# A change to a kernel

A Trainium2 kernel in Tile. Each change is traced through the code before it is run; then its result is given, and at the end why.

## The inputs

From the reference program:

~~~python
D_MODEL = 1024
BATCH = 1
SEQ = 2048
DEPTH = 1
GRID_W = 64
N_HEADS = 8
N_KV_HEADS = 2
HEAD_DIM = 64
GQA_GROUP = N_HEADS // N_KV_HEADS
ATTN_WIDTH = N_HEADS * HEAD_DIM
KV_WIDTH = N_KV_HEADS * HEAD_DIM
LRU_WIDTH = D_MODEL - ATTN_WIDTH
LRU_BLOCKS = 8
LRU_BLOCK = LRU_WIDTH // LRU_BLOCKS
LRU_C = 8.0
LRU_CONV_W = 4
D_FF = 3 * D_MODEL
FFN_CONV_W = 3
Q_BLOCK = 128
ROPE_THETA = 10000.0
EPS = 1e-6
IN_WIDTH = ATTN_WIDTH + 2 * KV_WIDTH + 2 * LRU_WIDTH
kernel_name = "hymba_attn_rglru_convffn_encoder"
_drawn_inputs = setup_inputs
def setup_inputs(seed: int = 0) -> dict:
    key = jax.random.key(seed)
    ks = jax.random.split(key, 32)
    f32 = jnp.float32
    def nrm(k, shape, scale):
        return jax.random.normal(k, shape, f32) * scale
    def gain(k, shape):
        return 1.0 + 0.02 * jax.random.normal(k, shape, f32)
    def lam_init(k):
        u = jax.random.uniform(k, (DEPTH, LRU_WIDTH), f32, 0.9, 0.999)
        a = u ** (1.0 / LRU_C)
        return jnp.log(a) - jnp.log1p(-a)
    L = DEPTH
    return {
        "x": jax.random.normal(ks[0], (BATCH, SEQ, D_MODEL), f32),
        "norm1_g": gain(ks[1], (L, D_MODEL)),
        "w_in": nrm(ks[2], (L, D_MODEL, IN_WIDTH), D_MODEL ** -0.5),
        "q_norm_g": gain(ks[3], (L, HEAD_DIM)),
        "k_norm_g": gain(ks[4], (L, HEAD_DIM)),
        "lru_conv_w": nrm(ks[5], (L, LRU_CONV_W, LRU_WIDTH), LRU_CONV_W ** -0.5),
        "lru_conv_b": nrm(ks[6], (L, LRU_WIDTH), 0.01),
        "wa_f": nrm(ks[7], (L, LRU_BLOCKS, LRU_BLOCK, LRU_BLOCK), LRU_BLOCK ** -0.5),
        "ba_f": nrm(ks[8], (L, LRU_BLOCKS, LRU_BLOCK), 0.01),
        "wx_f": nrm(ks[9], (L, LRU_BLOCKS, LRU_BLOCK, LRU_BLOCK), LRU_BLOCK ** -0.5),
        "bx_f": nrm(ks[10], (L, LRU_BLOCKS, LRU_BLOCK), 0.01),
        "lam_f": lam_init(ks[11]),
        "wa_b": nrm(ks[12], (L, LRU_BLOCKS, LRU_BLOCK, LRU_BLOCK), LRU_BLOCK ** -0.5),
        "ba_b": nrm(ks[13], (L, LRU_BLOCKS, LRU_BLOCK), 0.01),
        "wx_b": nrm(ks[14], (L, LRU_BLOCKS, LRU_BLOCK, LRU_BLOCK), LRU_BLOCK ** -0.5),
        "bx_b": nrm(ks[15], (L, LRU_BLOCKS, LRU_BLOCK), 0.01),
        "lam_b": lam_init(ks[16]),
        "w_out": nrm(ks[17], (L, D_MODEL, D_MODEL), D_MODEL ** -0.5),
        "norm2_g": gain(ks[18], (L, D_MODEL)),
        "w_up": nrm(ks[19], (L, D_MODEL, 2 * D_FF), D_MODEL ** -0.5),
        "up_conv_w": nrm(ks[20], (L, FFN_CONV_W, 2 * D_FF), FFN_CONV_W ** -0.5),
        "up_conv_b": nrm(ks[21], (L, 2 * D_FF), 0.01),
        "w_down": nrm(ks[22], (L, D_FF, D_MODEL), D_FF ** -0.5),
        "final_g": gain(ks[23], (D_MODEL,)),
    }
def setup_inputs(seed=0):
    import zlib
    import numpy as np
    out = dict(_drawn_inputs(seed))
    spreads = {}
    factors = {'norm1_g': 4.126,
     'q_norm_g': 8.0,
     'k_norm_g': 8.0,
     'ba_f': 43.027,
     'bx_f': 40.27,
     'ba_b': 47.772,
     'bx_b': 43.629,
     'norm2_g': 11.763,
     'up_conv_b': 22.38,
     'final_g': 8.447}
    for name, (base, spread) in spreads.items():
        noise = np.random.default_rng([zlib.crc32(name.encode()), seed]).standard_normal(out[name].shape)
        drawn = base * np.exp(spread * noise) if base else spread * noise
        out[name] = __import__('jax').numpy.asarray(drawn.astype(out[name].dtype))
    for name, factor in factors.items():
        out[name] = (out[name] * factor).astype(out[name].dtype)
    return out
~~~

## The kernel

This version passes the check below. Parts that the changes do not touch are left out, as marked.

~~~python
import math
from contextlib import ExitStack
import numpy as np
import concourse.bass as bass
import concourse.tile as tile
from concourse import mybir
from concourse._compat import with_exitstack
F32 = mybir.dt.float32
F32R = mybir.dt.float32r
BF16 = mybir.dt.bfloat16
I32 = mybir.dt.int32
AF = mybir.ActivationFunctionType
# ... lines 13 to 16 left out
S = 2048
D = 1024
KT = 8
NB = 4
# ... lines 21 to 23 left out
CT = 4
FT = 24
EPS = 1e-6
NU = NB * H
# ... lines 28 to 31 left out
def advance(g, n):
    for _ in range(n):
        next(g, None)
def tail_part(g, n):
    for _ in range(n):
        next(g, None)
        yield
def chain(*gens):
    for g in gens:
        yield from g
def run_all(*streams):
    live = [[g, 0, n] for g, n in streams if g is not None]
    while live:
        live.sort(key=lambda s: (s[1] + 1) / s[2])
        s = live[0]
        try:
            next(s[0])
# ... lines 49 to 51 left out
def weave(main, n, *sides):
    done = [0] * len(sides)
    for i in range(n):
        next(main, None)
        for j, (g, c, a, z) in enumerate(sides):
            due = min(c, max(0, -(-c * (i + 1 - a) // (z - a))))
            advance(g, due - done[j])
            done[j] = max(due, done[j])
    for _ in main:
        pass
@with_exitstack
def block_kernel(ctx, tc, x, g1, wqkv, wxy, qkg, rope, cw, cb, wg, bg, lam, w_out, g2,
                 w_up, ucw, ucb, w_down, gf, ident, out):
    nc = tc.nc
    ACT, DVE, POOL, PE, SP = nc.scalar, nc.vector, nc.gpsimd, nc.tensor, nc.sync
    def dma(out, in_, eng=SP):
# ... lines 68 to 73 stand in the diff
    lru_d = [dram.tile([128, 4, S], F32, name=f"lru_d{ct}") for ct in range(CT)]
    o_d = [dram.tile([4, 128, 512], F32, name=f"o_d{c}") for c in range(NB)]
    sig_d = dram.tile([NB * 4, 2, 512], F32, name="sig_d")
    rin_d = dram.tile([NB * 4, 2, 512], F32, name="rin_d")
    last_d = dram.tile([2, 192, 512], F32, name="last_d")
    mx_d = [dram.tile([1, 512], F32R, name=f"mx_d{i}") for i in range(2)]
    x1_d = [dram.tile([4, 128, D], F32, name=f"x1_d{c}") for c in range(NB)]
    h2_d = [dram.tile([128, KT, 512], F32, name=f"h2_d{c}") for c in range(NB)]
    t_d = [dram.tile([128, 4, 512], F32, name=f"t_d{k}") for k in range(4)]
    g_d = [dram.tile([128, S], F32, name=f"g_d{f}") for f in range(FT)]
    def rsqrt(pool, ss, n, scale, tag):
# ... lines 85 to 90 left out
        for _ in range(3):
# ... lines 92 to 106 left out
    def split(hi, lo, src, e_hi, e_lo):
        if e_hi is ACT:
            ACT.activation(out=hi, in_=src, func=AF.Copy)
        elif e_hi is POOL:
            POOL.tensor_scalar(hi, src, 1.0, 1.0, ALU.mult, ALU.mult)
        else:
            DVE.tensor_copy(hi, src)
        e_lo.tensor_tensor(out=lo, in0=src, in1=f32(hi), op=ALU.subtract)
    def transposed_split(ps_pool, src, g, dst, on_dve):
        for k in range(KT):
# ... lines 117 to 119 left out
            hi, lo, done = dst(k)
            if k not in on_dve:
                ACT.activation(out=hi, in_=tp, func=AF.Copy, scale=g[:, k:k + 1])
            else:
                DVE.tensor_scalar(hi, tp, g[:, k:k + 1], None, ALU.mult)
            DVE.scalar_tensor_tensor(out=lo, in0=tp, scalar=g[:, k:k + 1], in1=f32(hi), op0=ALU.mult, op1=ALU.subtract)
            if done:
                done()
            yield
    with tc.manual_schedule():
        idn = const.tile([128, 128], F32, name="idn")
        g1_s = const.tile([128, KT], F32, name="g1_s")
        g2_s = const.tile([128, KT], F32, name="g2_s")
        eps_s = const.tile([128, 1], F32, name="eps_s")
        rstd1 = const.tile([128, 16], F32, name="rstd1")
        def opener(stack, side="left"):
            def pool(name, bufs, **kw):
                return stack.enter_context(tc.tile_pool(name=name, bufs=bufs, side=side, **kw))
            return pool
        ph1 = ExitStack()
        pool = opener(ph1)
        hp = pool("hp", 9)
# ... lines 142 to 144 left out
        phr = ExitStack()
        pool = opener(phr, "right")
# ... lines 147 to 152 left out
        phy = ExitStack()
        wyp = opener(phy, "right")("b_wy", 1)
        xt, hT = {}, {}
        def load_x(b):
            xt[b] = []
            for r in range(4):
                t = xp.tile([128, D], F32, tag="x", name="x_t")
                dma(out=t, in_=x[(b * 4 + r) * 128:(b * 4 + r + 1) * 128, :])
                xt[b].append(t)
# ... lines 162 to 170 left out
        def prep(b, first, eng):
            for r0 in (0, 2):
                if first:
                    ss = t2p.tile([128, 2], F32, tag="ss", name="ss")
                    for r in (r0, r0 + 1):
                        junk = t2p.tile([128, D], BF16, tag="gy", name="junk")
                        ACT.activation(out=junk, in_=xt[b][r], func=AF.Square, accum_out=ss[:, r - r0:r - r0 + 1])
                        yield
                    y = rsqrt(t2p, ss, 2, 1.0 / D, "r2")
                    DVE.tensor_copy(rstd1[:, b * 4 + r0:b * 4 + r0 + 2], y)
                for r in (r0, r0 + 1):
                    y = rstd1[:, b * 4 + r:b * 4 + r + 1]
                    if eng is ACT:
                        ACT.activation(out=xt[b][r], in_=xt[b][r], func=AF.Copy, scale=y)
                    else:
                        eng.tensor_scalar(xt[b][r], xt[b][r], y, 1.0, ALU.mult, ALU.mult)
                    yield
# ... lines 188 to 201 stand in the diff
                    for k in range(KT):
                        mm(i, k)
                        if k % 2 and k < KT - 1:
                            yield
                    done(i)
                    yield
                return
            if ahead == 2:
                advance(tg, 2)
            for i, k in ((0, 0), (1, 0), (2, 0), (0, 1), (1, 1), (2, 1), (3, 0), (3, 1)):
                mm(i, k)
                if i % 2:
                    yield
                if i + k == 3:
                    next(tg, None)
            next(tg, None)
            for k in range(2, KT - 2):
                for i in range(n):
                    mm(i, k)
                    if i % 2:
                        if i == n - 1:
                            next(tg, None)
                        yield
            for _ in tg:
                pass
            for i in range(n):
                mm(i, KT - 2)
                mm(i, KT - 1)
                done(i)
                yield
# ... lines 232 to 261 left out
        def lru_conv(s, e, b, ct):
# ... lines 263 to 266 left out
            POOL.tensor_scalar(xc[:, 0:n], src(0), cw_s[:, ct, 0:1], cb_s[:, ct:ct + 1], ALU.mult, ALU.add)
# ... lines 268 to 271 left out
        def lru(s, e, b, xcs, ahead):
            n = e - s
            for c0 in range(0, CT, 2):
# ... lines 275 to 287 left out
                def inputs(ct, dr):
                    d = it[ct, dr] = gate(ct, 2 * dr + 1)
                    POOL.tensor_tensor(out=d[:, 0:n], in0=d[:, 0:n], in1=xcs[ct][:, 0:n], op=ALU.mult)
# ... lines 291 to 343 left out
        pieces = {0: [(0, 510)], 1: [(510, 1022)], 2: [(1022, 1534)], 3: [(1534, 1790), (1790, 2048)]}
        def lru_of(b):
            todo = [(s, e, {}) for s, e in pieces[b]]
            while todo:
                s, e, xcs = todo.pop(0)
                ahead = None
                if todo:
                    s2, e2, xcs2 = todo[0]
                    def ahead(ct):
                        xcs2[ct] = lru_conv(s2, e2, b, ct)
                yield from lru(s, e, b, xcs, ahead)
# ... lines 355 to 361 stand in the diff
            wp = wxp if ct < CT else wyp
            if ct in (2, 3):
                raw = [gyp.tile([128, 512], F32, tag="gy", name="raw").rearrange("p (a b) -> p a b", b=128)
                       for _ in range(2)]
                for j in range(2):
                    dma(out=raw[j], in_=wxy[ct][:, j * 4:j * 4 + 4, :])
            else:
                t = rawp.tile([128, KT, 128], F32, tag="raw", name="raw")
                dma(out=t, in_=wxy[ct])
                raw = [t[:, 0:4], t[:, 4:8]]
            hi = wp.tile([128, KT, 128], F32R, name=f"wx_hi{ct}")
            lo = wp.tile([128, KT, 128], F32R, name=f"wx_lo{ct}")
            wx[ct] = hi, lo
            return raw
        def split_w(ct, raw, e_hi=POOL, e_lo=POOL):
            hi, lo = wx[ct]
            for j in range(2):
                k = slice(j * 4, j * 4 + 4)
                split(hi[:, k], lo[:, k], raw[j], e_hi, e_lo)
        def project(b, ct0):
            ps = {}
            def mm(i, k):
                if i not in ps:
                    ps[i] = ps_m.tile([128, 512], F32, tag="pm", name="pm")
                w_hi, w_lo = wx[ct0 + i]
                hi, lo = hT[b][k]
                for n, (lh, rh) in enumerate(((w_hi, hi), (w_hi, lo), (w_lo, hi))):
                    PE.matmul(ps[i], lhsT=lh[:, k, :], rhs=rh, start=k == 0 and n == 0, stop=k == KT - 1 and n == 2)
            return ps, mm
        def xr_done(b, ct, ps):
            t = xrp.tile([128, 517], F32, tag="xr", name="xr")
            xr[b, ct] = t
            if b == 0:
                POOL.memset(t[:, 0:4], 0.0)
            else:
                POOL.tensor_scalar(t[:, 0:4], xr[b - 1, ct][:, 512:516], 1.0, 1.0, ALU.mult, ALU.mult)
            if b == NB - 1:
                POOL.memset(t[:, 516:517], 0.0)
            ACT.activation(out=t[:, 4:516], in_=ps[ct], func=AF.Copy)
        def emit_xr(b, tg, ahead=2):
            ps, mm = project(b, 0)
            yield from products(CT, mm, lambda ct: xr_done(b, ct, ps), tg, ahead)
        def emit_yr(b):
            ps, mm = project(b, CT)
            gy = {}
            def gelu(ct, src):
                ACT.activation(out=gy[ct], in_=src, func=AF.Gelu_apprx_tanh)
                dma(out=lru_d[ct][:, 3, b * 512:(b + 1) * 512], in_=gy[ct])
            def done(ct):
                if b < NB - 1:
                    gy[ct] = gyp.tile([128, 512], F32, tag="gy", name="gy")
                    if ct < CT - 1:
                        DVE.tensor_copy(gy[ct], ps[ct])
                    else:
                        gelu(ct, ps[ct])
                        for c in range(ct):
                            gelu(c, gy[c])
                elif ct % 2:
                    for c in (ct - 1, ct):
                        gy[c] = t2p.tile([128, 512], F32, tag="gy", name="gy")
                        gelu(c, ps[c])
            yield from products(CT, mm, done)
        def first_xr(tg, sides):
            ps, mm = project(0, 0)
            advance(tg, 2)
            next(sides)
            for i in range(CT):
                for k in range(4):
                    if i == 0:
                        next(tg, None)
                    mm(i, k)
                next(sides, None)
                next(tg, None)
            for i in range(CT):
                for k in range(4, KT):
                    mm(i, k)
                xr_done(0, i, ps)
        POOL.memset(eps_s, EPS)
# ... lines 440 to 442 left out
        dma(out=idn, in_=ident)
        dma(out=g1_s, in_=g1)
# ... lines 445 to 460 left out
        tg = trans(0, 1)
        split_w(2, raw[2])
        first_xr(tg, first_splits())
        raws = []
        more = iter([(slice(k, k + 2), slice(0, 512)) for k in range(0, KT, 2)]
                    + [(slice(k, k + 4), slice(512, 768)) for k in range(0, KT, 4)])
        def load_raw():
            cut = next(more, None)
            if cut:
                w = cut[1].stop - cut[1].start
                raws.append(rawp.tile([128, 1024 // w, w], F32, tag="raw", name="raw"))
                dma(out=raws[-1], in_=wqkv[:, cut[0], cut[1]])
        for b in range(NB - 1):
            if b == NB - 2:
# ... lines 475 to 481 stand in the diff
        wqp = opener(phx)("a_wq", 1)
        wq_hi = wqp.tile([128, KT, 512], F32R, name="wq_hi")
        wq_lo = wqp.tile([128, KT, 512], F32R, name="wq_lo")
        def split_wq():
            for k in range(0, KT, 2):
                split(wq_hi[:, k:k + 2, :], wq_lo[:, k:k + 2, :], raws.pop(0), POOL, DVE)
# ... lines 488 to 494 stand in the diff
            pool = opener(ph)
            wp = pool("a_w", 1)
# ... lines 497 to 503 stand in the diff
            wk_lo = wp.tile([128, KT, 256], F32R, name="wk_lo")
            def split_wk():
                for k in range(0, KT, 4):
                    split(wk_hi[:, k:k + 4, :], wk_lo[:, k:k + 4, :], raws.pop(0), ACT, DVE)
                    yield
                DVE.tensor_scalar(qkg_s[:, 0, :], qkg_s[:, 0, :], HD ** -0.5, None, ALU.mult)
            angles = {}
            def load_angles(b):
                angles[b] = s1.tile([128, 2, 4, HD], F32, tag="cs", name="cs")
                dma(out=angles[b], in_=rope[:, :, b * 4:b * 4 + 4, :])
            def tables(b):
                cs = angles.pop(b)
                tab = s1.tile([128, 2, 2, 4, HD], F32, tag="tab", name="tab")
                for i in range(2):
                    gcos = qkg_s[:, i:i + 1, :].to_broadcast([128, 4, HD])
                    POOL.tensor_tensor(out=tab[:, i, 0], in0=cs[:, 0], in1=gcos, op=ALU.mult)
                    for o in range(2):
                        gs = qkg_s[:, i:i + 1, 32 * (1 - o):32 * (1 - o) + 32].to_broadcast([128, 4, 32])
                        POOL.tensor_tensor(out=tab[:, i, 1, :, 32 * o:32 * o + 32],
# ... lines 523 to 529 stand in the diff
                ps = {}
                def mm(r, k):
                    if r not in ps:
                        ps[r] = (ps_k if ps_k and r < 2 else ps_m).tile([128, 512], F32, tag="pm", name="zk")[:, 0:256]
                    hi, lo = hT[b][k]
                    for n, (lh, rh) in enumerate(((hi, wk_hi), (hi, wk_lo), (lo, wk_hi))):
                        PE.matmul(ps[r], lhsT=lh[:, r * 128:(r + 1) * 128], rhs=rh[:, k, :],
                                  start=k == 0 and n == 0, stop=k == KT - 1 and n == 2)
                def done(r):
                    sq = s1.tile([128, 128], F32, tag="sqk", name="sq")
                    ACT.activation(out=sq, in_=ps[r][:, 0:128], func=AF.Square)
                    ACT.activation(out=zk_t[b][:, r, :], in_=ps[r][:, 0:128], func=AF.Copy)
                    vps = ps[r][:, 128:256].rearrange("p (g d) -> p g d", d=HD)
                    ACT.activation(out=vhl[:, r, :, 64:128], in_=vps, func=AF.Copy)
                    DVE.tensor_reduce(out=ssk[:, r * 2:r * 2 + 2],
                                      in_=sq.rearrange("p (h d) -> p h d", d=HD), axis=AX.X, op=ALU.add)
                    DVE.tensor_tensor(out=vhl[:, r, :, 0:64], in0=vps, in1=f32(vhl[:, r, :, 64:128]), op=ALU.subtract)
# ... lines 547 to 553 stand in the diff
                for r in range(4):
                    PE.transpose(tp[:, r * 128:(r + 1) * 128], zs[r], idn)
                t = (pp or sp_).tile([128, 2, 512], F32R, tag="plo" if pp else "t", name="t")
                if via:
                    f = fp or sp_.tile([128, 512], F32, tag="sq", name="tf")
                    ACT.activation(out=f, in_=tp, func=AF.Copy)
                    ACT.activation(out=t[:, 0], in_=f, func=AF.Copy)
                    POOL.tensor_tensor(out=t[:, 1], in0=f, in1=f32(t[:, 0]), op=ALU.subtract)
                else:
                    split(t[:, 0], t[:, 1], tp, ACT, DVE)
                dma(out=d.rearrange("e p q -> p e q"), in_=t)
# ... lines 565 to 567 left out
                                  op=ALU.mult)
                t2 = sp_.tile([128, 4, KV, HD], F32, tag="sq", name="t2")
                z4 = zk_t[b].rearrange("p r (h d) -> p r h d", d=HD)
                for o in range(2):
                    sin = tab[:, 1, 1, :, 32 * o:32 * o + 32].rearrange("p r (u d) -> p r u d", u=1)
                    DVE.tensor_tensor(out=t2[:, :, :, 32 * o:32 * o + 32], in0=z4[:, :, :, 32 * (1 - o):32 * (1 - o) + 32],
                                      in1=sin.to_broadcast([128, 4, KV, 32]), op=ALU.mult)
                cos = tab[:, 1, 0].rearrange("p r (u d) -> p r u d", u=1)
                DVE.tensor_tensor(out=z4, in0=z4, in1=cos.to_broadcast([128, 4, KV, HD]), op=ALU.mult)
                DVE.tensor_tensor(out=z4, in0=z4, in1=t2, op=ALU.add)
                yield
# ... lines 579 to 585 stand in the diff
                def mm(r, k):
                    if r not in ps:
                        ps[r] = ps_m.tile([128, 512], F32, tag="pm", name="zq")
                    hi, lo = hT[b][k]
                    for n, (lh, rh) in enumerate(((hi, wq_hi), (hi, wq_lo), (lo, wq_hi))):
                        PE.matmul(ps[r], lhsT=lh[:, r * 128:(r + 1) * 128], rhs=rh[:, k, :],
                                  start=k == 0 and n == 0, stop=k == KT - 1 and n == 2)
                def done(r):
                    sq = sp_.tile([128, 512], F32, tag="sq", name="sq")
                    ACT.activation(out=sq, in_=ps[r], func=AF.Square)
                    z = zps[1 - b % 2].tile([128, 512], F32, tag="zq", name="zq_s")
                    ACT.activation(out=z, in_=ps[r], func=AF.Copy)
                    DVE.tensor_reduce(out=ssq[:, r * 8:r * 8 + 8], in_=sq.rearrange("p (h d) -> p h d", d=HD),
                                      axis=AX.X, op=ALU.add)
# ... lines 600 to 606 stand in the diff
                    zs = [zq_t[b][r].rearrange("p (h d) -> p h d", d=HD) for r in (r0, r0 + 1)]
                    t2 = [sp_.tile([128, 8, HD], F32, tag="sq", name="t2") for _ in range(2)]
                    e1 = e2 = (POOL, POOL if (b, r0) == (0, 2) else DVE)
                    for i, z in enumerate(zs):
                        e1[i].tensor_tensor(out=z, in0=z, in1=y[:, i].to_broadcast([128, 8, HD]), op=ALU.mult)
                    for i, e in enumerate(e2):
                        sin = tab[:, 0, 1, r0 + i, :].rearrange("p (u o d) -> p u o d", u=1, o=2)
                        e.tensor_tensor(out=t2[i].rearrange("p h (o d) -> p h o d", o=2),
                                        in0=zs[i].rearrange("p h (o d) -> p h o d", o=2)[:, :, ::-1, :],
                                        in1=sin.to_broadcast([128, 8, 2, 32]), op=ALU.mult)
                    for i, z in enumerate(zs):
# ... lines 618 to 622 left out
            def q_out(b, pp=None, tp=None, fp=None):
                for p in range(4):
                    to_dram([zq_t[b][r][:, p * 128:(p + 1) * 128] for r in range(4)],
                            q_d[b][:, p * 128:(p + 1) * 128, :], pp, tp and tp(), b < 2, fp and fp())
                    yield
            def idle(n):
                for _ in range(n):
                    yield
            tabs = {}
            def load_kv(b):
                cols = slice(b * 512, (b + 1) * 512)
                for g in range(KV):
                    dma(out=ka[g][0:64, cols], in_=k_d[b][0, g * 64:(g + 1) * 64, :])
                    dma(out=ka[g][64:128, cols], in_=k_d[b][1, g * 64:(g + 1) * 64, :])
                    dma(out=kb[g][0:64, cols], in_=k_d[b][0, g * 64:(g + 1) * 64, :])
                dma(out=vt[:, b * 4:(b + 1) * 4, :, 0:128], in_=v_d[b])
# ... lines 639 to 645 stand in the diff
            rpool = opener(phk, "right")
            kvp = rpool("c_kv", 1)
            kc_ = rpool("c_k", 1)
            qp = rpool("c_q", 3)
# ... lines 650 to 656 stand in the diff
            for g in range(KV):
                POOL.memset(f32(kb[g][64:65, :]), 1.0)
            POOL.memset(f32(vt[:, :, :, 128:130]), 1.0)
            AHEAD = 12
            order = [(c, j) for c in range(NB - 1, -1, -1) for j in range(H)]
            zz = [kc_.tile([128, 4], F32R, name=f"zz{i}") for i in range(2)]
            ones_r = kc_.tile([128, 66], F32R, name="ones_r")
            qa, qb = {}, {}
            def load_q(u):
                if u >= NU:
                    return
# ... lines 668 to 675 left out
            POOL.memset(f32(ones_r), 0.0)
            POOL.memset(f32(ones_r[:, 64:65]), 1.0)
# ... lines 678 to 702 left out
            def max_row(u):
                if u < NU:
                    dma(out=qb[u][64:65, :], in_=mx_d[u % 2])
            def load_k(b):
                load_kv(b)
                yield
            def prefill():
                for m in range(AHEAD):
                    max_step(m)
                    if m == 7:
# ... lines 713 to 730 stand in the diff
            pre, post = prefill(), q_post(0, tabs[0])
            weave(q_proj(0), 16, (k_rope(0, tabs[0]), 1, 0, 1), (chain(k_out(0), load_k(0), q_out(1)), 6, 3, 8),
                  (pre, 4, 2, 6), (pre, 4, 9, 16), (post, 1, 10, 11))
# ... lines 734 to 740 stand in the diff
        pool = opener(phw)
        wop = pool("d_w", 1)
        lp = pool("d_l", 2)
        mlps = {1: pool("d_ml", 1)}
        mps = {1: pool("d_m", 1)}
        wo_hi = wop.tile([128, KT, D], F32R, name="wo_hi")
        wo_lo = wop.tile([128, KT, D], F32R, name="wo_lo")
        stb = wop.tile([128, CT], F32, name="stb")
        def split_wo():
            for k in range(KT):
# ... lines 751 to 755 left out
                for j in range(4):
                    cols = slice(j * 256, j * 256 + 256)
                    POOL.tensor_tensor(out=wo_lo[:, k, cols], in0=raw[:, cols], in1=f32(wo_hi[:, k, cols]),
# ... lines 759 to 764 left out
        def mix_parts(v):
# ... lines 766 to 770 left out
            def parts(pool, src, t):
                m = mix_tile(pool, t)
                hi, lo = m[:, 0:256], m[:, 256:512]
                split(hi, lo, src, ACT, DVE)
                return hi, lo
# ... lines 776 to 782 left out
            def lru_part(ct):
                a, bq, hf, gy = (ld[ct][:, i, :] for i in range(4))
                hb = lp.tile([128, 256], F32, tag="hb", name="hb")
                DVE.tensor_tensor_scan(out=hb[:, ::-1], data0=a[:, ::-1], data1=bq[:, ::-1],
                                       initial=0.0 if v == 2 * NB - 1 else stb[:, ct:ct + 1],
# ... lines 788 to 792 left out
            for ct in (0, 1):
                lru_part(ct)
                ld.append(load(ct + 2))
# ... lines 796 to 811 left out
        with ExitStack() as ph:
            pool = opener(ph)
# ... lines 814 to 864 left out
            def finish(u):
# ... lines 866 to 895 left out
                POOL.tensor_tensor(out=e0, in0=e0, in1=y, op=ALU.add)
# ... lines 897 to 899 left out
                POOL.tensor_tensor(out=e0, in0=e0, in1=z0, op=ALU.add)
# ... lines 901 to 910 left out
                POOL.tensor_tensor(out=e0, in0=e0, in1=rr, op=ALU.mult)
# ... lines 912 to 914 left out
            late = q_out(0, plp, lambda: ps_mx.tile([128, 2, 512], F32, tag="mx", name="tz")[:, 0],
                         lambda: f32(php.tile([128, 2, 512], F32R, tag="phi", name="tf")[:, 0]))
            LATE = (2, 4, 6, 8)
            def attention():
# ... lines 919 to 922 left out
                for m in range(8 * NU):
# ... lines 924 to 935 left out
                    for g in ends:
                        next(g, None)
                    if m in LATE:
                        next(late)
                    if m == LATE[-1] + 1:
                        phz.close()
                        fp2 = opener(phk, "right")("c_f2", 2)
# ... lines 943 to 958 left out
                for g in ends:
                    yield from g
                yield from finish(NU - 1)
# ... lines 962 to 964 left out
            run_all((att, 10), (mix_parts(2 * NB - 1), 7))
        phk.close()
        phb, pht, phs, phf = ExitStack(), ExitStack(), ExitStack(), ExitStack()
        pool = opener(phb)
        ops_.append(pool("d_o", 1))
# ... lines 970 to 972 left out
        rpool = opener(phf, "right")
# ... lines 974 to 977 left out
        phx = ExitStack()
        axp = opener(phx, "right")("e_ax", 1)
        rpool = opener(pht, "right")
# ... lines 981 to 983 left out
        ps_t = [opener(phs, "right")("d_pt", 4, space=PSUM)]
        NV = 2 * NB
# ... lines 986 to 990 left out
        def emit_out(v):
            ss = sp_.tile([128, 2], F32, tag="ss", name="ss")
            x1t[v] = []
            for r in range(2):
                n0 = 2 * v + 1 - r
                rows = slice((1 - r) * 128, (2 - r) * 128)
                ps = [ps_m.tile([128, 512], F32, tag="po", name="po") for _ in range(2)]
                x1 = xt.pop(n0)
                for i in range(2):
                    n = 0
                    for k in (4, 5, 6, 7, 0, 1, 2, 3):
                        hi, lo = mix[v, k]
                        for lh, rh in ((hi, wo_hi), (hi, wo_lo), (lo, wo_hi)):
# ... lines 1004 to 1013 left out
                x1t[v].append(x1)
# ... lines 1015 to 1022 left out
        def finish_last():
            w = 3
            a, y, b, rr = (hs.tile([128, 512], F32, tag="st", name="fl") for _ in range(4))
# ... lines 1026 to 1033 left out
            POOL.tensor_tensor(out=a, in0=a, in1=y, op=ALU.add)
            POOL.tensor_tensor(out=a, in0=a, in1=b, op=ALU.add)
# ... lines 1036 to 1041 left out
            POOL.tensor_tensor(out=a, in0=a, in1=rr, op=ALU.mult)
            yield
            dma(out=o_d[0][3], in_=a)
        def emit_h2(v):
            src = x1t.pop(v)
            for k0 in range(0, KT, 2):
# ... lines 1048 to 1061 left out
        def load_w(i):
# ... lines 1063 to 1065 left out
            for t in (steps[i][1], FT + steps[i][1]):
                raw = rawp.tile([128, KT, 128], F32, tag="raw", name="raw")
                dma(out=raw, in_=w_up[t])
                raws[i].append(flat(raw))
                yield
        def load_b(h, k, n=0):
            got[h, k] = []
            for kk in (k, k + 4):
                for c in (2 * h, 2 * h + 1):
                    t = tbp[n].tile([128, 512], F32, tag=f"b{len(got[h, k])}", name="b")
                    dma(out=t, in_=h2_d[c][:, kk, :])
                    got[h, k].append(t)
# ... lines 1078 to 1091 left out
        def b_forms(h, k):
            if (h, k) not in t3s:
                for _ in b_sums(h, k, DVE):
                    pass
# ... lines 1096 to 1113 left out
        def a_srcs(i):
# ... lines 1115 to 1117 left out
            POOL.tensor_tensor(out=s1, in0=a21, in1=a22, op=ALU.add)
            yield a11
            POOL.tensor_tensor(out=s2, in0=s1, in1=a11, op=ALU.subtract)
            yield s2
            POOL.tensor_tensor(out=a21, in0=a11, in1=a21, op=ALU.subtract)
# ... lines 1123 to 1125 left out
            POOL.tensor_tensor(out=s4, in0=a12, in1=s2, op=ALU.subtract)
# ... lines 1127 to 1129 left out
        def a_first():
            for j, src in enumerate(a_srcs(0)):
                t = axp.tile([128, 2, 128], F32R, tag=f"x{j}", name="ax")
                split(t[:, 0], t[:, 1], src[:, 0:128], ACT, DVE)
                first.append((src, t))
# ... lines 1135 to 1137 left out
        nxt = mix_parts(NV - 2)
        next(nxt)
        more = iter(())
        for v in range(NV - 1, -1, -1):
# ... lines 1142 to 1144 left out
            advance(nxt, 1)
# ... lines 1146 to 1148 left out
            if v == 1:
                more = chain(load_b(1, 1), a_first(), b_sums(1, 1, POOL))
            advance(more, 2)
            advance(nxt, 1)
            run_all((tail_part(nxt, 4), 4), (tail_part(out_, 6), 6))
            if v < NV - 1:
                next(last, None)
            h2_ = emit_h2(v + 1) if v + 1 < NV else iter(())
            advance(nxt, 1)
            advance(out_, 2)
            advance(nxt, 1)
# ... lines 1160 to 1163 left out
            if v < NV - 1:
                next(last, None)
# ... lines 1166 to 1174 left out
            nxt = mix_parts(v - 2) if v > 1 else None
            if nxt:
                next(nxt)
            else:
                nxt = iter(())
            for _ in out_:
                pass
            load_x(2 * v - 2)
        phs.close()
        phb.close()
        phw.close()
        phu = ExitStack()
        pool = opener(phu)
        phk2 = ExitStack()
        ps_k = opener(phk2)("e_pk", 1, space=PSUM)
        ps_t.append(opener(pht, "right")("e_pt", 1, space=PSUM))
# ... lines 1191 to 1194 left out
        def mms(i, j, k, ps, start, stop, more=False):
            whi, wlo = fa[i][j](k)
            hi, lo = fb[j, k][:, 0], fb[j, k][:, 1]
            for n, (lh, rh) in enumerate(((whi, hi), (whi, lo), (wlo, hi))):
# ... lines 1199 to 1207 left out
        def run(g):
            for _ in g:
                pass
        fa[0] = [cut(t) for _, t in first]
        run(by_tile(0, 0))
        ap = pool("e_a", 9)
        fkp.append(pool("e_f1", 1))
        forms = b_forms(1, 1)
        more = {}
        for j in ORDER:
# ... lines 1218 to 1220 left out
            next(forms)
        fa[0] = [cut(more[j]) for j in range(7)]
        tbp.append(pool("e_b2", 1))
# ... lines 1224 to 1226 left out
        fkp.append(pool("e_f2", 1))
        scale_rows(0)
        h2_ = emit_h2(0)
        for n, j in enumerate(by_tile(0, 1)):
            if n > 2:
                next(h2_)
        pht.close()
        phx.close()
        fkp.append(pool("e_f3", 1))
        rpool = opener(phy := ExitStack(), "right")
# ... lines 1237 to 1244 left out
        dma(out=ucw_s, in_=ucw)
        dma(out=ucb_s, in_=ucb)
        for t in (yg, yv):
            POOL.memset(t[:, 0:1], 0.0)
            POOL.memset(t[:, D + 1:D + 4], 0.0)
        def a_forms(i, srcs_=None):
# ... lines 1251 to 1257 left out
            now = next(srcs)
            while now is not None:
                then = next(srcs, None)
                t = ap.tile([128, 2, 512], F32R, tag="a", name="fa")
                split(t[:, 0], t[:, 1], now, ACT, DVE)
                fa[i].append(cut(t))
# ... lines 1264 to 1319 left out
        def step(i, before, side, nxt):
            run(load_w(i + 2))
            b = {}
            for slot, j in enumerate((0, 1, 2, 3, 4, 5, 6)):
# ... lines 1324 to 1331 left out
                next(before, None)
# ... lines 1333 to 1340 left out
                next(nxt, None)
                next(side, None)
            run(before)
            def rest():
                add(v1c, u2, b[2])
                yield from conv(i)
            return rest()
        def sums_ahead():
            for k in range(4):
                yield from load_b(0, k)
                for _ in range(10):
                    yield
                yield from b_sums(0, k, DVE)
# ... lines 1354 to 1359 left out
                for _ in range(3):
# ... lines 1361 to 1363 left out
                for _ in range(6):
                    yield
        ring, todo = [], []
        def load_ring():
# ... lines 1368 to 1377 left out
            ring.append(t)
        def step_by_tile(i, before, made, change=False):
            for k in range(made, 4):
# ... lines 1381 to 1383 left out
                for n, j in enumerate(by_tile(i, k)):
                    if k == 3:
                        out = out or out_by_tile()
                        next(out)
                    else:
                        next(before, None)
# ... lines 1390 to 1401 left out
        for i in range(1, len(steps)):
            if i == FT - 2:
                run(side)
                for _ in range(9):
# ... lines 1406 to 1412 left out
        with ExitStack() as ph:
            pool = opener(ph)
            units = [(c, f) for c in range(NB - 1, -1, -1) for f in range(FT)]
            gw, x1s, po, rw = {}, {}, {}, {}
            HELD = 3
            def load(n):
# ... lines 1419 to 1421 left out
                if n == 0:
                    wraw = flat(rawp.tile([128, KT, 128], F32, tag="raw", name="wraw"))
# ... lines 1424 to 1430 left out
            def prep0():
# ... lines 1432 to 1439 left out
                w_hi = flat(rawp.tile([128, KT, 128], F32R, tag="raw", name="dw"))
# ... lines 1441 to 1446 left out
            def prep(n):
                if n >= len(units):
                    return
                load(n)
                load(n + 1)
                load(n + 2)
                wraw, graw = rw[n]
                g = gp.tile([128, 2, 512], F32R, tag="g", name="dg")
                w = wp.tile([128, 2, D], F32R, tag="w", name="dw")
                split(g[:, 0], g[:, 1], graw, ACT, POOL)
                split(w[:, 0], w[:, 1], wraw, ACT, DVE)
                gw[n] = lambda a, rows: g[:, a, rows], lambda b, j: w[:, b, j * 512:(j + 1) * 512]
# ... lines 1459 to 1497 left out
            phu.close()
            phk2.close()
# ... lines 1500 to 1504 left out
            next(left)
            for n in range(1, HELD):
                prep(n)
# ... lines 1508 to 1510 left out
            phy.close()
            phf.close()
# ... lines 1513 to 1518 left out
            for n0 in range(0, len(units), FT):
                c = units[n0][0]
                if n0 == 0:
                    for n in range(1, HELD):
                        prep(HELD + n - 1)
                        for r in range(4):
                            down(n, r)
                    prep(2 * HELD - 1)
                else:
                    for r in range(4):
                        for n in range(n0, n0 + HELD):
                            down(n, r)
                        if r < HELD:
                            prep(n0 + HELD + r)
                for n in range(n0 + HELD, n0 + FT - HELD):
                    prep(n + HELD)
# ... lines 1535 to 1538 left out
                for r in range(4):
                    for n in range(n0 + FT - HELD, n0 + FT):
                        down(n, r)
                    if r < HELD:
                        prep(n0 + FT + r)
                    now = finish_rows(c, r)
                    next(now)
                    for _ in last:
                        pass
                    last = now
            for _ in last:
                pass
# ... lines 1551 to 1556 left out
    tab = np.stack([np.concatenate([cos, cos], 1), np.concatenate([-sin, sin], 1)])
    return np.ascontiguousarray(tab.reshape(2, 16, 128, HD).transpose(2, 0, 1, 3)).astype(np.float32)
def kernel(**inputs):
    import concourse.bacc as bacc
    from concourse.bass_utils import run_bass_kernel_spmd
# ... lines 1562 to 1566 left out
    ktile = lambda m: m.reshape(KT, 128, -1).transpose(1, 0, 2)
    col = lambda v, n: v.reshape(n, 128).T
    wqkv = ktile(np.concatenate([heads(w[:, :AW]), heads(w[:, AW:AW + KW]), w[:, AW + KW:AW + 2 * KW]], 1))
    wxy = w[:, AW + 2 * KW:].reshape(KT, 128, 2 * CT, 128).transpose(2, 1, 0, 3)
# ... lines 1571 to 1578 left out
    arrays = {
        "x": a["x"][0],
        "g1": col(a["norm1_g"][0], KT),
# ... lines 1582 to 1591 left out
        "g2": col(a["norm2_g"][0], KT),
        "w_up": a["w_up"][0].reshape(KT, 128, 2 * FT, 128).transpose(2, 1, 0, 3),
# ... lines 1594 to 1601 left out
    for name, v in arrays.items():
        v = np.ascontiguousarray(v)
        feed[f"in_{name}"] = v
        args.append(nc.dram_tensor(f"in_{name}", v.shape, mybir.dt.from_np(v.dtype), kind="ExternalInput").ap())
    args.append(nc.dram_tensor("out_0", (S, D), F32, kind="ExternalOutput").ap())
# ... lines 1607 to 1610 left out
~~~

## The check

Each version is built for the chip and then run in the instruction-level simulator with its race detector on. The run must end, and the outputs must be finite and agree with the reference within bounds. A version can fail by a data race, a semaphore race, a deadlock, NaN or inf, wrong values, a read of memory that it has not written, or a refusal by the build. The simulator fills memory that was never written with NaN and refuses most reads of bytes that still belong to an earlier tile. Tile gives a tile its slot at its first write; tiles of one tag take their slots in the order in which the code first writes them, while other ready work may be reordered; a deadlock over slots is found when the kernel is built. The race detector takes semaphore waits and drains, with what follows from them, as order. Queue order serves between TensorE's matmuls and transposes, except in the row-tile case below; on another engine it does not order a compute instruction's write after an earlier compute instruction's read, whatever the distance. It also counts as data races, when nothing orders them, two engines on one PSUM bank and 32-partition quadrant, reads included; two matmuls from different row tiles of one tiling mode into one bank and quadrant; and two Pool instructions in which different Q7 cores both read or both write the same 16 partitions, the cores being counted from each operand's start partition. A wait on an engine's compute instruction covers its earlier compute instructions. Most reads of SBUF or PSUM bytes last written under another tensor's name are refused, padding included.

## Change 1, to the kernel above

~~~diff
--- before.py
+++ after.py
@@ -68,6 +68,7 @@
         eng.dma_start(out=raw_bits(out), in_=raw_bits(in_))
     const = ctx.enter_context(tc.tile_pool(name="const", bufs=1))
     dram = ctx.enter_context(tc.tile_pool(name="dram", bufs=1, space=DRAM))
+    hT_d = [dram.tile([KT, 2, 128, 512], F32R, name=f"hT_d{c}") for c in range(NB - 1)]
     q_d = [dram.tile([2, H * HD, 512], F32R, name=f"q_d{c}") for c in range(NB)]
     k_d = [dram.tile([2, 128, 512], F32R, name=f"k_d{c}") for c in range(NB)]
     v_d = [dram.tile([128, 4, KV, 128], F32R, name=f"v_d{c}") for c in range(NB)]
@@ -188,14 +189,41 @@
         def trans(b, after, on_dve=()):
             hT[b] = []
             def dst(k):
-                p = hpx[-1] if b % 2 == 0 and k < (2 if len(hpx) < 2 else 1) else hp
+                p = hpx if b % 2 == 0 and k < 2 else hp
                 hi = p.tile([128, 512], F32R, tag="hi", name="h_hi")
                 lo = p.tile([128, 512], F32R, tag="lo", name="h_lo")
                 hT[b].append((hi, lo))
-                return hi, lo, None
+                def keep():
+                    dma(out=hT_d[b][k, 0], in_=hi)
+                    dma(out=hT_d[b][k, 1], in_=lo)
+                return hi, lo, keep if b < NB - 1 else None
             yield from transposed_split(ps_t, xt.pop(b), g1_s, dst, on_dve)
             if after is not None:
                 load_x(after)
+        def fetch(b):
+            hT[b] = []
+            for k in range(KT):
+                hi = hp.tile([128, 512], F32R, tag="hi", name="h_hi")
+                lo = hp.tile([128, 512], F32R, tag="lo", name="h_lo")
+                dma(out=hi, in_=hT_d[b][k, 0])
+                dma(out=lo, in_=hT_d[b][k, 1])
+                hT[b].append((hi, lo))
+                yield
+        def by_tiles(n, mm, done, nxt=None):
+            for k in range(KT - 2):
+                for i in range(n):
+                    mm(i, k)
+                    if i % 2 and (i < n - 1 or k % 2):
+                        yield
+                if nxt:
+                    next(nxt)
+            for i in range(n):
+                mm(i, KT - 2)
+                mm(i, KT - 1)
+                done(i)
+                yield
+            for _ in nxt or ():
+                pass
         def products(n, mm, done, tg=None, ahead=2):
             if tg is None:
                 for i in range(n):
@@ -355,7 +383,7 @@
         phx = ExitStack()
         pool = opener(phx)
         wxp = pool("b_wx", 1)
-        hpx = [pool("b_hx", 2)]
+        hpx = pool("b_hx", 2)
         gyp = pool("b_gy", 4)
         wx = {}
         def load_w(ct):
@@ -475,7 +503,7 @@
                 load_raw()
                 load_raw()
             side = lru_of(b)
-            tg = trans(b + 1, (2, 3, 2)[b], (3,))
+            tg = trans(b + 1, (2, 3, None)[b], (3,))
             weave(emit_yr(b), 16, (prep(b + 1, True, POOL), 9, 0, 8), (side, 17, 0, 16), (tg, 3, 9, 15))
             weave(emit_xr(b + 1, tg, 3), 16, (side, 18, 0, 16))
         phx.close()
@@ -488,7 +516,7 @@
                 load_raw()
                 yield
         tail = lru_of(NB - 1)
-        weave(emit_yr(NB - 1), 16, (tail, 30, 0, 16), (prep(2, False, POOL), 4, 4, 16), (split_wq(), 4, 1, 13))
+        weave(emit_yr(NB - 1), 16, (tail, 30, 0, 16), (split_wq(), 4, 1, 13))
         phy.close()
         phk = ExitStack()
         with ExitStack() as ph:
@@ -497,7 +525,7 @@
             s1 = pool("a_s1", 1)
             sp_ = pool("a_s", 2)
             zps = [pool("a_z", 4)]
-            phz, phh = ExitStack(), ExitStack()
+            phz = ExitStack()
             qkg_s = wp.tile([128, 2, HD], F32, name="qkg_s")
             dma(out=qkg_s, in_=qkg)
             wk_hi = wp.tile([128, KT, 256], F32R, name="wk_hi")
@@ -523,7 +551,7 @@
                                            in0=cs[:, 1, :, 32 * o:32 * o + 32], in1=gs, op=ALU.mult)
                 return tab
             zq_t, zk_t = {}, {}
-            def kv_proj(b, tg=None):
+            def kv_proj(b, nxt=None):
                 zk_t[b] = s1.tile([128, 4, 128], F32, tag="zk", name="zk_s")
                 ssk = sp_.tile([128, 8], F32, tag="ssk", name="ssk")
                 vhl = s1.tile([128, 4, KV, 128], F32R, tag="vhl", name="vhl")
@@ -547,7 +575,7 @@
                     if r == 3:
                         dma(out=v_d[b], in_=vhl)
                         zk_t[b, "y"] = inv_sqrt(sp_, ssk, 8, 1.0 / HD, "r8")
-                yield from products(4, mm, done, tg)
+                yield from by_tiles(4, mm, done, nxt)
             def to_dram(zs, d, pp=None, tp=None, via=False, fp=None):
                 if tp is None:
                     tp = ps_t.tile([128, 512], F32, tag="tp", name="tz")
@@ -579,7 +607,7 @@
             def k_out(b):
                 to_dram([zk_t[b][:, r, :] for r in range(4)], k_d[b])
                 yield
-            def q_proj(b, tg=None):
+            def q_proj(b, nxt=None):
                 ssq = sp_.tile([128, 32], F32, tag="ssq", name="ssq")
                 zq_t[b] = []
                 ps = {}
@@ -600,7 +628,7 @@
                     zq_t[b].append(z)
                     if r % 2:
                         zq_t[b, r // 2] = (rsqrt if b == 3 else inv_sqrt)(sp_, ssq[:, r * 8 - 8:r * 8 + 8], 16, 1.0 / HD, "r16")
-                yield from products(4, mm, done, tg)
+                yield from by_tiles(4, mm, done, nxt)
             def q_post(b, tab):
                 for r0 in (0, 2):
                     y = zq_t[b, r0 // 2].rearrange("p (r h o) -> p r h o", r=2, o=1)
@@ -639,7 +667,7 @@
             ps_k = None
             load_angles(3)
             weave(q_proj(3), 16, (tail, 28, 0, 16), (split_wk(), 3, 4, 14))
-            weave(kv_proj(3), 16, (tail, 11, 0, 16))
+            weave(kv_proj(3, fetch(2)), 16, (tail, 11, 0, 16))
             tabs[3] = tables(3)
             load_angles(2)
             phr.close()
@@ -650,7 +678,6 @@
             zps.append(opener(phz, "right")("a_z2", 4))
             phq = ExitStack()
             ps_k = opener(phq, "right")("a_pk", 2, space=PSUM)
-            hpx.append(opener(phh)("a_hx", 1))
             ka = [kvp.tile([128, S], F32R, name=f"ka{g}") for g in range(KV)]
             kb = [kvp.tile([65, S], F32R, name=f"kb{g}") for g in range(KV)]
             vt = kvp.tile([128, 16, KV, 130], F32R, name="vt")
@@ -713,18 +740,18 @@
                         max_store(0)
                     yield
             for b in (2, 1):
-                weave(q_proj(b, trans(b, b - 1)), 16,
+                weave(q_proj(b), 16,
                       (chain(k_rope(b + 1, tabs[b + 1]), k_out(b + 1), q_post(b + 1, tabs[b + 1])), 4, 0, 16))
                 load_kv(b + 1)
                 tabs[b] = tables(b)
                 load_angles(b - 1)
-                weave(kv_proj(b), 16, (q_out(b + 1), 4, 3, 15), (prep(b - 1, False, POOL), 4, 2, 14))
+                weave(kv_proj(b, fetch(b - 1)), 16, (q_out(b + 1), 4, 3, 15))
             phq.close()
             ps_mx = opener(phk, "right")("c_pmx", 1, space=PSUM)
             ps_k = None
             load_q(0)
             load_q(1)
-            weave(kv_proj(0, trans(0, None)), 16,
+            weave(kv_proj(0), 16,
                   (chain(k_rope(1, tabs[1]), k_out(1), q_post(1, tabs[1])), 4, 0, 12))
             tabs[0] = tables(0)
             load_kv(1)
@@ -734,7 +761,6 @@
             advance(post, 1)
             max_row(0)
             run_all((pre, 4))
-            phh.close()
         phx.close()
         ph1.close()
         phw = ExitStack()
~~~

### Trace

1. Hunks in order.
 - New DRAM `hT_d`: three tiles `[8, 2, 128, 512]` F32R.
 - `trans`: `hpx` becomes a plain pool; a `keep` callback stores hi/lo for b < 3. New `fetch` refills `hp` tags `hi`/`lo` from `hT_d`. New `by_tiles` is a k-outer product loop.
 - `hpx = pool("b_hx", 2)`.
 - `trans(3)` no longer loads x block 2.
 - `prep(2, ...)` leaves the emit_yr(3) weave.
 - `phh` goes.
 - `kv_proj` and `q_proj` take `nxt` and use `by_tiles`.
 - `kv_proj(3, fetch(2))`; pool `a_hx` goes.
 - The later weaves use `q_proj(b)`, `kv_proj(b, fetch(b - 1))` and `kv_proj(0)`, with no `prep` or `trans`. `phh.close()` goes.

2. Who writes `hT_d`? `transposed_split` calls `done()` after the `lo` write, so `keep` stores both halves. `hi`, `lo` and `k` are locals of each `dst` call, so no late binding occurs. trans(0) needs 9 nexts to finish: `first_xr` gives 2, then 4+1 at i=0, then 3, making 10. trans(1) and trans(2) are drained by `for _ in tg` in `products`. All 8 k, both halves, of blocks 0 to 2 are therefore stored under the same name before `fetch`. The Trainium skill's DMA page says two DMAs on one queue are not ordered without a semaphore wait; Tile tracks the write and read of the DRAM tile and generates that wait, as for `k_d` and `load_kv`. Closed.

3. Are the operands legal? `hT_d[b][k, 0]` is `[128, 512]` F32R, matching `hi`. An F32R tile filled by DMA and used in matmul already exists in `ka`. The DMA touches only SBUF and DRAM. Closed.

4. `hp` slots, 9 per tag. trans(3) holds 8 and hT[2]'s 6 `hp` tiles are dead after emit_yr(2), so fetch(2) k=0 takes the ninth. Its k=1 is drawn after the k=1 matmuls of kv_proj(3), when hT[3][0]'s last reader, `mm(3, 0)`, is in the code. Middle: k=5 takes hT[3][4]. Last: six nexts occur in the k loop, and k=6 and 7 come in `for _ in nxt or ()`, after every `mm`. q_proj(3) precedes kv_proj(3), so no later reader exists. fetch(1) and fetch(0) repeat this behind q_proj(2) and q_proj(1). `keep`'s read is one more accessor that a release must cover. Closed.

5. x tiles: trans pops blocks 0 to 3, loaded by the opening code (left out), trans(0, 1), trans(1, 2) and trans(2, 3). The removed preps would have needed x blocks 2, 1 and 0 again; no `trans` asks for them now. `xt` ends empty, as before. SBUF only shrinks, by one `a_hx` slot pair. Closed.

6. PSUM: `by_tiles` opens four accumulators at once, also in q_proj(3), kv_proj(3) and q_proj(0), which formerly opened one after another. emit_xr already holds four `pm` tiles from `ps_m` while `lru_of` runs beside it, and the old q_proj(2) held four too. Each accumulator is its own tile, with `start` at k=0, n=0 and `stop` at k=7, n=2. The PSUM request of `max_step`, beside q_proj(0), is left out.

7. Yields of `by_tiles(4)`: k=0 gives 1 (i=1); k=1 gives 2; k=2 gives 1; k=3 gives 2; k=4 gives 1; k=5 gives 2. That is 9. Then done(0) to done(3) yield as numbers 10 to 13. `weave` still passes 16. The former `products` with `tg` gave 4 + 8 + 4 = 16, and without `tg` 4 × 4 = 16. So every `done` now comes earlier within the weave when compared with the `tg` form: done(1) moves from i=13 to i=10, and done(3) from i=15 to i=12.

8. Does `post` at i=10 in the q_proj(0) weave find its inputs? Eleven nexts of main have run by then; the eleventh executes done(1), which sets `zq_t[0, 0]`. It is met exactly, with no trip to spare. No KeyError.

9. Do the earlier dones meet slots still in use? For kv_proj(0), done(0) is at i=9 and first writes `zk` (pool `a_s1`, 1 buffer). Its side of 4 over 0..12 has due 2 at i=3, so `k_out(1)` is already traced. Closed.

10. For q_proj(2), the side is `chain(k_rope(3), k_out(3), q_post(3))`, 4 over 0..16. Due is ceil(4(i+1)/16): 1 at i=0, 2 at i=4, 3 at i=8, 4 at i=12. k_rope takes one trip and k_out one; `q_post` takes two, as `(post, 1, 10, 11)` plus `advance(post, 1)` confirm. So q_post(3) r0=0 runs at i=8 and r0=2 at i=12.
 `next(main, None)` precedes the sides in each trip. At i=12 done(3) of q_proj(2) is therefore written first, and q_post(3) r0=2 after it.

11. What does done(3) take? `zq_t[b, r // 2] = (rsqrt if b == 3 else inv_sqrt)(sp_, ..., "r16")`, from `sp_ = pool("a_s", 2)`. Results of block 3: A=(3,0), B=(3,1). Both stay live, since `q_post` reads them as `y`. Block 2: C at done(1), i=10, takes A's slot, free after i=8. D at done(3), i=12, needs B's slot. B is last read by q_post(3) r0=2, later in the same trip. D thus asks for a slot whose release lies behind it in code order. Formerly done(3) came at i=15, after the read at i=12.

12. Can the wait resolve itself? q_post(3) r0=2 multiplies by `y` on POOL for its first row tile and DVE for its second. Either queue may be behind work that waits for D. The code stands under `tc.manual_schedule()`; if code order holds there, D waits for both of B's readers, and a reader on a queue that also carries D's chain waits behind it. Only moving that reader ahead would free it. The bodies of `rsqrt` and `inv_sqrt`, with their exact tags and engines, are left out. Should they keep results in separate tags for the two functions, block 2 escapes, but q_proj(1) repeats the pattern with inv_sqrt on both sides: (2,1) is read at i=12 after (1,1) is requested.

13. Other tags at these trips: `sq` tiles of done are read in the same done, and `zq` alternates `zps[0]`/`zps[1]` with q_out two blocks back already traced. In kv_proj(b), `r8` is requested long after k_rope(b+1). No second fault in these tags.

14. Weighing: the DRAM round trip, slot rotation of `hp`, shapes and accumulation all close. The fault found is the r16 result of done(3), requested at i=12 ahead of the read that frees its slot, because 13 yields run in a 16-trip weave. It would be met at build as a slot cycle, unless ready work is moved ahead or the hidden helper has spare buffers. The forecast is a deadlock, with real doubt on those two points.

Verdict before the run: it deadlocks (chance of passing: 42 in 100).

### Result

The version deadlocked.

~~~text
DeadlockException: Deadlock detected!
Tile cs_3238 (needed by I-3239, InstDMACopy from kernel.py::68) is waiting for a slot of tag 'cs' (without tag= or offset=, a tile's tag is its name) of pool 'a_s1' (bufs=1); all of that tag's slots are held by cs_3012.
Tile r16y_3206 (needed by I-3208, InstActivation from kernel.py::99) is waiting for a slot of tag 'r16y' (without tag= or offset=, a tile's tag is its name) of pool 'a_s' (bufs=2); all of that tag's slots are held by r16y_2742, r16y_3175.
Tile tab_3231 (needed by I-3232, InstTensorTensor from kernel.py::547) is waiting for a slot of tag 'tab' (without tag= or offset=, a tile's tag is its name) of pool 'a_s1' (bufs=1); all of that tag's slots are held by tab_3005.
If the tiles on a line above must be live at the same time, raise bufs= for their tag or give some of them another tag.
  line 1633, in kernel: with tile.TileContext(nc) as tc:
~~~

## Why change 1 failed

Another version passed the same check. Against the failing version:

~~~diff
--- before.py
+++ after.py
@@ -213,7 +213,7 @@
             for k in range(KT - 2):
                 for i in range(n):
                     mm(i, k)
-                    if i % 2 and (i < n - 1 or k % 2):
+                    if i % 2:
                         yield
                 if nxt:
                     next(nxt)
@@ -575,7 +575,7 @@
                     if r == 3:
                         dma(out=v_d[b], in_=vhl)
                         zk_t[b, "y"] = inv_sqrt(sp_, ssk, 8, 1.0 / HD, "r8")
-                yield from by_tiles(4, mm, done, nxt)
+                yield from (by_tiles(4, mm, done, nxt) if b else products(4, mm, done))
             def to_dram(zs, d, pp=None, tp=None, via=False, fp=None):
                 if tp is None:
                     tp = ps_t.tile([128, 512], F32, tag="tp", name="tz")
@@ -607,7 +607,7 @@
             def k_out(b):
                 to_dram([zk_t[b][:, r, :] for r in range(4)], k_d[b])
                 yield
-            def q_proj(b, nxt=None):
+            def q_proj(b):
                 ssq = sp_.tile([128, 32], F32, tag="ssq", name="ssq")
                 zq_t[b] = []
                 ps = {}
@@ -628,7 +628,7 @@
                     zq_t[b].append(z)
                     if r % 2:
                         zq_t[b, r // 2] = (rsqrt if b == 3 else inv_sqrt)(sp_, ssq[:, r * 8 - 8:r * 8 + 8], 16, 1.0 / HD, "r16")
-                yield from by_tiles(4, mm, done, nxt)
+                yield from (by_tiles if b in (1, 2) else products)(4, mm, done)
             def q_post(b, tab):
                 for r0 in (0, 2):
                     y = zq_t[b, r0 // 2].rearrange("p (r h o) -> p r h o", r=2, o=1)
~~~

The rule: by the message, tag `r16y` of pool `a_s` has `bufs=2`, so with both slots held its next tile waits until a holder's last use, here by a reader in `q_post`, has finished. Code order puts that reader behind the request.

`if i % 2 and (i < n - 1 or k % 2):` yields once for even k and twice for odd k, 9 times over six k, so `by_tiles` makes 13 trips in a 16-trip weave. In q_proj(2), done(1) falls at i=10 and done(3) at i=12. The side reaches `q_post` for r0=2 also at i=12, but `weave` calls `next(main, None)` first.

Instruction numbers fit: r16y_2742 is (3,1), r16y_3175 is (2,0), and r16y_3206 is (2,1), asked for while (3,1) is unread. The rest follows: `q_post(3)` still has to read tab_3005, so tab_3231 of `tables(2)` waits; cs_3012 is read by those tables, so cs_3238 waits.

The former `products` with `tg` yielded 16 times and put done(3) at i=15; that protected the same tags. The repair's `if i % 2:` gives 12 + 4 = 16 trips, with (3,1) read at i=12 and done(3) at i=15. This cures the order. The hunks for b = 0 and 3 do not bear on these two tiles. With 16 trips, though, `q_proj(0)` cannot keep `by_tiles`: done(1) would fall at i=13, while `(post, 1, 10, 11)` looks up `zq_t[0, 0]` at i=10; `products` sets it at i=7.

On a chip. The build stops while the instructions are being ordered, so no program exists and nothing reaches a chip.

The trace in hindsight. The forecast was right, for the right cause. Steps 7, 10 and 11 decided it: 13 trips, main before sides, then D asking for B's slot. Recounted: yields 9 + 4; due rises at i=0, 4, 8, 12; all agree. 

Step 12 left open whether `rsqrt` and `inv_sqrt` share a tag, their bodies being left out; the message settles it with r16y_2742 and r16y_3175 in one tag. It also settles that the ready work was not moved ahead. The step's second case, q_proj(1), was never reached (not run); the passing version lacks it, since `by_tiles` there also takes 16 trips. Step 11's assumption that r16 comes from `a_s` with two buffers is confirmed too.

To carry over. When a generator woven at fixed trip counts is replaced, count its yields again and place each tile request against the side's last read of the slot it needs, remembering that the main generator advances first in a trip.
